# A change to a kernel

A Trainium2 kernel in raw Bass. Each change is traced through the code before it is run; then its result is given, and at the end why.

## The inputs

From the reference program:

~~~python
D_MODEL = 1024
BATCH = 1
SEQ = 512
DEPTH = 1
CHUNK = 64
CONV_WIDTH = 512
CONV_KERNEL = 31
RWKV_WIDTH = 512
RWKV_HEAD = 64
RWKV_HEADS = RWKV_WIDTH // RWKV_HEAD
LORA_W = 64
LORA_A = 64
LORA_G = 128
N_EXPERTS = 64
TOP_K = 8
N_GROUPS = 8
TOPK_GROUPS = 4
D_EXPERT = 256
D_SHARED = 256
ROUTED_SCALE = 2.5
EXPERT_BLOCK = 256
RMS_EPS = 1e-6
LN_EPS = 1e-5
GN_EPS = 64e-5
COL_CONV = 2 * CONV_WIDTH
COL_RWKV = 3 * RWKV_WIDTH + LORA_W + LORA_A + LORA_G
COL_GATE = 2 * D_MODEL
D_IN = COL_CONV + COL_RWKV + COL_GATE
kernel_name = 'hybrid_conv_rwkv7_moe_stream_encoder'
_drawn_inputs = setup_inputs
def setup_inputs(seed: int = 0) -> dict:
    key = jax.random.key(seed)
    keys = jax.random.split(key, 40)
    counter = [0]
    def nk():
        k = keys[counter[0]]
        counter[0] += 1
        return k
    def nrm(shape, scale):
        return jax.random.normal(nk(), shape, jnp.float32) * scale
    def gain(shape):
        return 1.0 + nrm(shape, 0.05)
    L, D, CW, RW = DEPTH, D_MODEL, CONV_WIDTH, RWKV_WIDTH
    return {
        'x': nrm((BATCH, SEQ, D), 1.0),
        'c': nrm((BATCH, D), 1.0),
        'w_ada': nrm((L, D, 6 * D), 0.5 * D ** -0.5),
        'b_ada': nrm((L, 6 * D), 0.02),
        'norm_mix_pre': gain((L, D)),
        'norm_mix_post': gain((L, D)),
        'norm_ffn_pre': gain((L, D)),
        'norm_ffn_post': gain((L, D)),
        'w_in': nrm((L, D, D_IN), D ** -0.5),
        'mu_shift': jax.random.uniform(nk(), (L, COL_RWKV), jnp.float32),
        'conv_w': nrm((L, CONV_KERNEL, CW), CONV_KERNEL ** -0.5),
        'conv_b': nrm((L, CW), 0.02),
        'conv_ln_g': gain((L, CW)),
        'conv_ln_b': nrm((L, CW), 0.02),
        'p_conv': nrm((L, CW, D), CW ** -0.5),
        'w0': nrm((L, RW), 1.0) - 1.5,
        'w2': nrm((L, LORA_W, RW), LORA_W ** -0.5),
        'a0': nrm((L, RW), 0.5),
        'a2': nrm((L, LORA_A, RW), 0.5 * LORA_A ** -0.5),
        'g2': nrm((L, LORA_G, RW), LORA_G ** -0.5),
        'k_k': 0.85 + nrm((L, RW), 0.05),
        'k_a': gain((L, RW)),
        'r_k': nrm((L, RWKV_HEADS, RWKV_HEAD), 0.1),
        'gn_g': gain((L, RW)),
        'gn_b': nrm((L, RW), 0.02),
        'p_rwkv': nrm((L, RW, D), RW ** -0.5),
        'w_o': nrm((L, D, D), D ** -0.5),
        'w_router': nrm((L, D, N_EXPERTS), D ** -0.5),
        'b_router': nrm((L, N_EXPERTS), 0.01),
        'we_gate': nrm((L, N_EXPERTS, D, D_EXPERT), D ** -0.5),
        'we_up': nrm((L, N_EXPERTS, D, D_EXPERT), D ** -0.5),
        'we_down': nrm((L, N_EXPERTS, D_EXPERT, D), D_EXPERT ** -0.5),
        'ws_gate': nrm((L, D, D_SHARED), D ** -0.5),
        'ws_up': nrm((L, D, D_SHARED), D ** -0.5),
        'ws_down': nrm((L, D_SHARED, D), D_SHARED ** -0.5),
    }
def setup_inputs(seed=0):
    import zlib
    import numpy as np
    out = dict(_drawn_inputs(seed))
    spreads = {}
    factors = {'norm_ffn_post': 4.123, 'conv_b': 2.874, 'conv_ln_b': 3.646, 'k_k': 3.247, 'gn_b': 5.184}
    for name, (base, spread) in spreads.items():
        noise = np.random.default_rng([zlib.crc32(name.encode()), seed]).standard_normal(out[name].shape)
        drawn = base * np.exp(spread * noise) if base else spread * noise
        out[name] = __import__('jax').numpy.asarray(drawn.astype(out[name].dtype))
    for name, factor in factors.items():
        out[name] = (out[name] * factor).astype(out[name].dtype)
    return out
~~~

## The kernel

This version passes the check below. Parts that the changes do not touch are left out, as marked.

~~~python
from contextlib import ExitStack
import concourse.bass as bass
from concourse import mybir
F32 = mybir.dt.float32
F32R = mybir.dt.float32r
BF16 = mybir.dt.bfloat16
I32 = mybir.dt.int32
U32 = mybir.dt.uint32
ALU = mybir.AluOpType
ACT = mybir.ActivationFunctionType
AX = mybir.AxisListType
P = 128
D = 1024
S = 512
# ... lines 15 to 25 left out
NE, NG, PER, TOPK, TOPG = 64, 8, 8, 8, 4
# ... lines 27 to 96 left out
def project(nc, w, keep, mix):
    with ExitStack() as stack:
# ... lines 99 to 263 left out
        def _(pe):
# ... lines 265 to 323 left out
            for n, (s, t) in enumerate(Z_TILES):
# ... lines 325 to 334 left out
                for k in range(KD):
# ... lines 336 to 338 left out
                    for i, (weights, h) in enumerate(((w_hi[:, n // 2 % 2, k, cs], h_hi), (w_hi[:, n // 2 % 2, k, cs], h_lo),
                                                      (w_lo[:, k, cs], h_hi))):
                        last = pe.matmul(pz[n % 3][:, :], weights, h[:, k, :],
# ... lines 342 to 436 left out
def rwkv(nc, w, keep, mix):
    with ExitStack() as stack:
# ... lines 439 to 730 left out
        def _(pe):
            pe.wait_ge(s_w, 48)
            pe.wait_ge(s_act, 2)
            for j, (weights, inputs) in enumerate(((loras[0:LORA_W, :], zr[0:LORA_W, 12, :]), (loras[LORA_W:P, :], zr[LORA_W:P, 12, :]),
                                                   (g2[:, :], zr[:, 13, :]))):
                for r in range(RT_):
                    if j:
                        pe.wait_ge(s_loraA, RT_ * (j - 1) + r + 1)
                    pe.matmul(bank(r), weights[:, r * P:(r + 1) * P], inputs, start=True, stop=True).then_inc(s_lora, 1)
# ... lines 740 to 767 left out
            def turn(source, dst, c):
# ... lines 769 to 771 left out
            def turn_k(c):
                if c:
                    pe.wait_ge(s_KVA, 2 * c)
                turn(k_, 2, c).then_inc(s_K, 1)
            def turn_v(c):
# ... lines 777 to 780 left out
                turn(v_, 3, c).then_inc(s_V, 1)
            def turn_b(c):
                pe.wait_ge(s_Bs, c + 1)
                pe.wait_ge(s_Y0A, c + 1)
                turn(aB, 3, c).then_inc(s_B, 1)
# ... lines 786 to 1137 left out
def merge(nc, w, keep, mix):
    with ExitStack() as stack:
# ... lines 1140 to 1159 left out
        s_y = m.sem("p3_rwkv_out")
# ... lines 1161 to 1202 left out
        def _(act):
# ... lines 1204 to 1214 left out
            for t in range(NT):
                act.wait_ge(s_o, 2 * t + 2)
                for half in range(2):
                    act.wait_ge(s_y, RT_)
# ... lines 1219 to 1235 left out
        def _(pe):
# ... lines 1237 to 1243 left out
            for j, (p_w, src, s_in, s_ready) in enumerate(((p_conv, co, s_pc, None), (p_rwkv, y, s_pr, s_y))):
# ... lines 1245 to 1269 left out
        def _(dve):
# ... lines 1271 to 1292 left out
            for r in range(RT_):
# ... lines 1294 to 1296 left out
                link(V.tensor_scalar(y[:, r, :], y[:, r, :], vcol("gn_g", r), vcol("gn_b", r), ALU.mult, ALU.add))
                link(V.tensor_tensor(y[:, r, :], y[:, r, :], mix.bonus[:, r, :], ALU.add))
                V.tensor_tensor(y[:, r, :], y[:, r, :], mix.gate_r[:, r, :], ALU.mult).then_inc(s_y, 1)
                if r < 3:
                    gate_product(3 + r)
            for n in range(6, 2 * KD):
                gate_product(n)
            dve.wait_ge(s_x, 16)
            for t in range(NT):
                dve.wait_ge(s_r, 2 * t + 1)
                gt, g2row, shift = keep.mod[:, 2 * D:3 * D], keep.mod[:, 4 * D:5 * D], keep.mod[:, 3 * D:4 * D]
                for half in range(2):
                    cs = slice(half * N, half * N + N)
                    link.sign(V.scalar_tensor_tensor(out=h2(t)[:, cs], in0=bank[(2 * t + half) % 4][:, :],
                                                     scalar=rstd[:, 0, t:t + 1], in1=gt[:, cs], op0=ALU.mult, op1=ALU.mult))
                link.wait()
                V.tensor_tensor(x[:, t, :], x[:, t, :], h2(t), ALU.add).then_inc(s_x1, 1)
                dve.wait_ge(s_r, 2 * t + 2)
                dve.wait_ge(s_x1, t + 1)
                link(V.scalar_tensor_tensor(out=h2(t), in0=x[:, t, :], scalar=rstd[:, 1, t:t + 1], in1=g2row,
                                            op0=ALU.mult, op1=ALU.mult))
                V.tensor_tensor(h2(t), h2(t), shift, ALU.add).then_inc(s_h2, 1)
MAXB = NE + S * TOPK // P - 1
NO_TOKEN, NO_ROW = 8 * S, 16 * S * TOPK
BIG = 1e30
def route(nc, w, keep, moe):
    with ExitStack() as stack:
        m = Memory(nc, stack)
        scratch = m.sb("scratch4", [P, 5 * D])
        spare = [0]
        def old(*shape):
            size = 1
            for n in shape:
                size *= n
            spare[0] += size
            assert spare[0] <= 5 * D
            flat = scratch[:, spare[0] - size:spare[0]]
            names = "abc"[:len(shape)]
            if len(shape) == 1:
                return flat
            return flat.rearrange("p (%s) -> p %s" % (" ".join(names), " ".join(names)), **dict(zip(names, shape)))
        h2 = moe.xg
        h2T = m.sb("h2T", [P, KD, S])
        br = m.sb("b_router", [P, NE])
        ws = m.sb("ws", [P, 2, KD, DE])
        sig, gu = m.sb("sig4", [P, 2, DE]), m.sb("gu4", [P, 2, DE])
        hT = m.sb("hT4", [P, 2, 2, P])
        E = [P, NT, NE]
        wsd, wr, g8 = old(2, D), old(KD, NE), old(NT, NG, 8)
        scores, biased, sel, gated, left, rank, resets = (old(NT, NE) for _ in range(7))
        gs, top4, top8 = (m.sb(n, [P, NT, 8]) for n in ("gs", "top4", "top8"))
        gleft = m.sb("gleft", [P, NT, NG])
        gmask = m.sb("gmask", [P, NT, NG])
        total, over = m.sb("total", [P, NT]), m.sb("over", [P, NT])
        toki, tokf, pi, pf = m.sb("toki", [P, NT], I32), m.sb("tokf", [P, 3, NT]), m.sb("pi", [P, 1], I32), m.sb("pf", [P, 1])
        iota_i = m.sb("iota_i", [P, S], I32)
        values = m.sb("table_values", [P, NT * NE, 3])
        colf, before = m.sb("colf4", [P, P]), m.sb("before", [P, P])
        cnt, more, ends, done_, part = (old(NE) for _ in range(5))
        bf = m.sb("bf", [P, 4])
        bank = [m.bank(f"d{i}") for i in range(8)]
        s_h, s_wr, s_ws = [m.sem(f"p4_h2_{t}_in") for t in range(NT)], m.sem("p4_router_in"), m.sem("p4_shared_in")
        s_io = m.sem("p4_iotas")
        s_t, s_tA, s_tV = m.sem("p4_h2_turned"), m.sem("p4_h2T_by_scalar"), m.sem("p4_h2T_by_vector")
        s_lg, s_sc = m.sem("p4_logits"), m.sem("p4_scores")
        s_sel, s_tri = m.sem("p4_selected"), m.sem("p4_before_mask")
        s_pos, s_blk, s_blkp = m.sem("p4_places"), m.sem("p4_blocks"), m.sem("p4_blocks_turned")
        s_s, s_sA, s_sV = m.sem("p4_shared_up"), m.sem("p4_shared_sigmoid"), m.sem("p4_shared_hidden")
        s_ht, s_htA = m.sem("p4_hidden_turned"), m.sem("p4_hiddenT")
        s_dn, s_dnA = m.sem("p4_shared_down"), m.sem("p4_shared_out")
        s_v = m.sem("p4_vector_chain")
        block = stack.enter_context(nc.Block())
        @block.sync
        def _(sp):
            for t in range(NT):
                sp.dma_start(h2[:, t, :], keep.h2_dram[t * P:(t + 1) * P, :]).then_inc(s_h[t], 16)
            sp.dma_start(wr[:, :, :], w["w_router"][0].rearrange("(k p) n -> p k n", p=P)).then_inc(s_wr, 16)
            sp.dma_start(br[:, :], w["b_router"][0].rearrange("(a n) -> a n", a=1).to_broadcast([P, NE])).then_inc(s_wr, 16)
            for j, name in enumerate(("ws_gate", "ws_up")):
                sp.dma_start(ws[:, j, :, :], w[name][0].rearrange("(k p) n -> p k n", p=P)).then_inc(s_ws, 16)
            sp.dma_start(wsd[:, :, :], w["ws_down"][0].rearrange("(k p) n -> p k n", p=P)).then_inc(s_ws, 16)
            for b in range(moe.RING):
                moe.load_gate_up(sp, b, b)
                moe.load_down(sp, b, b)
        @block.gpsimd
        def _(pool):
            pool.iota(toki[:, :], [[P, NT]], base=0, channel_multiplier=1).then_inc(s_io, 1)
            pool.iota(pi[:, :], [[0, 1]], base=0, channel_multiplier=1).then_inc(s_io, 1)
            pool.iota(iota_i[:, :], [[1, S]], base=0, channel_multiplier=0).then_inc(s_io, 1)
            pool.memset(resets[:, :, :], 1.0).then_inc(s_io, 1)
            pool.memset(moe.offsets[:, 0:1], float(NO_TOKEN)).then_inc(s_io, 1)
            pool.memset(moe.offsets[:, 1:2], float(NO_ROW)).then_inc(s_io, 1)
            pool.wait_ge(s_io, 6)
            pool.memset(resets[:, :, 0:1], 0.0).then_inc(s_io, 1)
        @block.scalar
        def _(act):
            for t in range(NT):
                act.wait_ge(s_t, 2 * t + 1)
                act.activation(h2T[:, 0:4, t * P:(t + 1) * P], bank[0][:, :].rearrange("p (k s) -> p k s", k=4),
                               ACT.Copy).then_inc(s_tA, 1)
            act.wait_ge(s_lg, 1)
            act.activation(scores[:, :, :], bank[2][:, 0:NT * NE].rearrange("p (t e) -> p t e", t=NT),
                           ACT.Sigmoid).then_inc(s_sc, 1)
            def sigmoid(t):
                act.wait_ge(s_s, t + 1)
                if t >= 2:
                    act.wait_ge(s_sV, t - 1)
                act.activation(sig[:, t % 2, :], bank[4 + t % 2][:, 0:DE], ACT.Sigmoid).then_inc(s_sA, 1)
            sigmoid(0)
            for t in range(NT):
                if t < NT - 1:
                    sigmoid(t + 1)
                act.wait_ge(s_ht, t + 1)
                if t >= 2:
                    act.wait_ge(s_dn, t - 1)
                act.activation(hT[:, t % 2, :, :], bank[3][:, 0:2 * P].rearrange("p (k s) -> p k s", k=2),
                               ACT.Copy).then_inc(s_htA, 1)
                act.wait_ge(s_dn, t + 1)
                for half in range(2):
                    act.activation(moe.shared[:, t, half * N:half * N + N], bank[6 + half][:, :], ACT.Copy).then_inc(s_dnA, 1)
        @block.tensor
        def _(pe):
            for t in range(NT):
                pe.wait_ge(s_h[t], 16)
                for half in range(2):
                    if t:
                        pe.wait_ge((s_tA, s_tV)[half], t)
                    for k in range(4):
                        c0 = (half * 4 + k) * P
                        mm = pe.transpose(bank[half][:, k * P:(k + 1) * P], h2[:, t, c0:c0 + P], keep.ident[:, :])
                    mm.then_inc(s_t, 1)
            pe.wait_ge(s_wr, 32)
            pe.wait_ge(s_tA, NT)
            pe.wait_ge(s_tV, NT)
            for t in range(NT):
                for k in range(KD):
                    mm = pe.matmul(bank[2][:, t * NE:(t + 1) * NE], h2T[:, k, t * P:(t + 1) * P], wr[:, k, :],
                                   start=(k == 0), stop=(k == KD - 1))
            mm.then_inc(s_lg, 1)
            pe.wait_ge(s_ws, 48)
            def shared_up(t):
                if t >= 2:
                    pe.wait_ge(s_sV, t - 1)
                for k in range(KD):
                    mm = pe.matmul(bank[4 + t % 2][:, :], h2T[:, k, t * P:(t + 1) * P], ws[:, :, k, :],
                                   start=(k == 0), stop=(k == KD - 1))
                mm.then_inc(s_s, 1)
            def shared_down(t):
                pe.wait_ge(s_sV, t + 1)
                if t:
                    pe.wait_ge(s_htA, t)
                for k in range(2):
                    mm = pe.transpose(bank[3][:, k * P:(k + 1) * P], gu[:, t % 2, k * P:(k + 1) * P], keep.ident[:, :])
                mm.then_inc(s_ht, 1)
                pe.wait_ge(s_htA, t + 1)
                if t:
                    pe.wait_ge(s_dnA, 2 * t)
                for half in range(2):
                    for k in range(2):
                        mm = pe.matmul(bank[6 + half][:, :], hT[:, t % 2, k, :], wsd[:, k, half * N:half * N + N],
                                       start=(k == 0), stop=(k == 1))
                mm.then_inc(s_dn, 1)
            def places():
                pe.wait_ge(s_sel, 1)
                pe.wait_ge(s_tri, 1)
                for t in range(NT):
                    for u in range(t + 1):
                        pe.matmul(bank[0][:, t * NE:(t + 1) * NE], before[:, :] if u == t else keep.ones[:, :], sel[:, u, :],
                                  start=(u == 0), stop=(u == t))
                for u in range(NT):
                    mm = pe.matmul(bank[1][:, 0:NE], keep.ones[:, :], sel[:, u, :], start=(u == 0), stop=(u == NT - 1))
# ... lines 1468 to 1482 left out
        def _(dve):
# ... lines 1484 to 1541 left out
            for t in range(NT):
                link.sign(V.tensor_scalar(values[:, t * NE:(t + 1) * NE, 0], gated[:, t, :], over[:, t:t + 1], SCALE, ALU.mult, ALU.mult))
                link.sign(V.tensor_scalar(values[:, t * NE:(t + 1) * NE, 1], sel[:, t, :], 0.0, tokf[:, 1, t:t + 1], ALU.mult, ALU.add))
# ... lines 1545 to 1547 left out
            for t in range(NT):
                link.sign(V.tensor_scalar(values[:, t * NE:(t + 1) * NE, 2], rank[:, t, :], tokf[:, 2, t:t + 1], None, ALU.add))
# ... lines 1550 to 1558 left out
            link.sign(V.tensor_tensor(moe.place[:, :, :], left[:, :, :],
                                      bank[0][:, 0:NT * NE].rearrange("p (t e) -> p t e", t=NT), ALU.add))
            link(V.tensor_copy(cnt[:, :], bank[1][:, 0:NE]))
# ... lines 1562 to 1565 left out
            link(V.tensor_tensor_scan(ends[:, :], keep.ones[:, 0:NE], more[:, :], float(NE), ALU.mult, ALU.add))
            link(V.tensor_copy(moe.n_blocks[0:1, :], ends[0:1, NE - 1:NE]))
# ... lines 1568 to 1572 left out
            link(V.tensor_scalar(bf[:, 3:4], bf[:, 3:4], float(1 - NE), float(P), ALU.add, ALU.mult))
            link(V.tensor_scalar(bf[:, 2:3], bf[:, 2:3], float(NE - 1), None, ALU.min))
            link(V.tensor_scalar(part[:, 0:1], pf[:, :], float(NE), None, ALU.is_lt))
# ... lines 1576 to 1583 left out
def plan_experts(nc, m, w, keep, moe):
    moe.RING = 4
    with ExitStack() as first_use:
        raw = Memory(nc, first_use)
        gate_up = [moe.x1] + [raw.sb(f"gate_up{i}", [P, NT, D]) for i in range(1, moe.RING)]
    low = [moe.low0] + [m.sb(f"gate_up_low{i}", [P, 2, KD, DE], F32R) for i in range(1, moe.RING)]
    moe.gate_up = [t[:, :, :].rearrange("p a d -> p (a d)").rearrange("p (j k n) -> p j k n", j=2, k=KD) for t in gate_up]
    moe.low = low
    moe.down = m.sb("down_ring", [P, moe.RING, 2, D])
    moe.place = m.sb("place", [P, NT, NE])
    moe.parts = m.sb("table_parts", [P, NT, NE, 3, 3], BF16)
    moe.iota = m.sb("iota", [P, S])
    moe.xg = m.sb("xg", [P, 4, D])
    moe.blocks = m.sb("blocks", [1, 2, P], I32)
    moe.n_blocks = m.sb("n_blocks", [1, 1], I32)
    moe.offsets = m.sb("offsets", [P, 2])
    moe.s_gate_up = [m.sem(f"expert_gate_up{i}_in") for i in range(moe.RING)]
    moe.s_down = [m.sem(f"expert_down{i}_in") for i in range(moe.RING)]
    moe.rows = nc.dram_tensor("expert_rows", (S * TOPK, D), F32, kind="Internal").ap()
    halves = [w["we_gate"][0].rearrange("e (p k) n -> e p k n", k=KD), w["we_up"][0].rearrange("e (p k) n -> e p k n", k=KD)]
    last = w["we_down"][0].rearrange("e (p k) n -> e p k n", k=2)
    def of(part, expert):
        return part[expert] if isinstance(expert, int) else part[bass.ds(expert, 1)].rearrange("a p k n -> (a p) k n")
    def load_gate_up(engine, expert, slot):
        for j, part in enumerate(halves):
            engine.dma_start(moe.gate_up[slot][:, j, :, :], of(part, expert)).then_inc(moe.s_gate_up[slot], 16)
    def load_down(engine, expert, slot):
        engine.dma_start(moe.down[:, slot, :, :], of(last, expert)).then_inc(moe.s_down[slot], 16)
    moe.load_gate_up, moe.load_down = load_gate_up, load_down
def experts(nc, w, keep, moe):
    with ExitStack() as stack:
        m = Memory(nc, stack)
        RING = moe.RING
        hot = m.sb("hot", [P, 2, NT, P], BF16)
        column = m.sb("column", [P, 2, NT, 9], BF16)
        number = m.sb("number", [P, 4, 3])
        tokens = m.sb("tokens", [P, 4, 1], U32)
        row_ids = m.sb("row_ids", [P, 4, 1], U32)
        x_hi, x_lo = m.sb("x_hi", [P, 2, KD, P], F32R), m.sb("x_lo", [P, 2, KD, P], F32R)
        w_hi = m.sb("gate_up_high", [P, 2, 2, KD, DE], F32R)
        sig = m.sb("sig5", [P, 2, DE])
        hid = m.sb("hid", [P, 2, DE])
        hT = m.sb("hT5", [P, 2, 2, P])
        y = m.sb("y5", [P, 2, D])
        carrier = m.sb("carrier", [1, 2])
        px = [m.bank(f"px{i}") for i in range(2)]
        pgu = [m.bank(f"p_gate_up{i}") for i in range(2)]
        py = [m.bank(f"py{i}") for i in range(2)]
        ph, pid = m.bank("ph"), m.bank("pid")
        s_gather, s_scatter = m.sem("p5_gather_may_start"), m.sem("p5_scatter_may_start")
        s_hot = m.sem("p5_one_hot")
        s_hi, s_lo = m.sem("p5_weights_high"), m.sem("p5_weights_low")
        s_id = m.sem("p5_numbers_product")
        s_sum = m.sem("p5_numbers_whole")
        s_num, s_rows = m.sem("p5_token_numbers"), m.sem("p5_row_numbers")
        s_xg = [m.sem(f"p5_gathered{i}") for i in range(4)]
        s_x = m.sem("p5_x_turned")
        s_xhi, s_xlo = m.sem("p5_x_high"), m.sem("p5_x_low")
        s_gu = m.sem("p5_gate_up")
        s_sig, s_t, s_hid = m.sem("p5_sigmoid"), m.sem("p5_silu"), m.sem("p5_hidden")
        s_h, s_hA = m.sem("p5_hidden_turned"), m.sem("p5_hiddenT")
        s_y, s_yA, s_yV = m.sem("p5_down"), m.sem("p5_y_by_scalar"), m.sem("p5_y_by_vector")
        s_x1 = m.sem("p5_x1_in")
        s_out = [m.sem(f"p5_scattered{i}") for i in range(2)]
        block = stack.enter_context(nc.Block())
        MAIN = NE - 4
        STEPS = (MAXB + 3) // 4 * 4
        PIECES = 4
        def exact(ap):
            return ap.bitcast(F32)
        def piece(i):
            return slice(i * KD // PIECES, (i + 1) * KD // PIECES)
        def steps(engine, stages, last=None):
            most = max(lead for lead, _ in stages)
            for i in range(-most, 4):
                for lead, code in stages:
                    if i + lead >= 0 and (i >= 0 or i + lead < lead):
                        code(i + lead, i + lead, True)
            with engine.Fori(1, MAIN // 4) as turn:
                for u in range(4):
                    for lead, code in stages:
                        code(4 * turn + (u + lead), u + lead, True)
            count = engine.value_load(moe.n_blocks[0:1, 0:1], min_val=NE, max_val=MAXB)
            with engine.Fori(MAIN // 4, STEPS // 4) as turn:
                with engine.If(4 * turn < count):
                    for u in range(4):
                        for lead, code in stages:
                            with engine.If(4 * turn + (u + lead) < count):
                                code(4 * turn + (u + lead), u + lead, False)
                                if last is not None and lead == 0:
                                    last(4 * turn + u, u)
        def split_of(engine, semaphore, b, i):
            engine.wait_ge(semaphore, PIECES * b + (i + 1))
        def taken(engine, semaphore, b, back):
            if isinstance(b, int) and b < back:
                return
            engine.wait_ge(semaphore, b - back + 1)
        def slot_done(engine, semaphores, b, u, per):
            if isinstance(b, int):
                engine.wait_ge(semaphores[b % 4], per * (b // 4 + 1))
            else:
                engine.wait_ge(semaphores[u % 4], per // 4 * b + (per - per // 4 * (u % 4)))
        def scattered(engine, b, u):
            if isinstance(b, int):
                engine.wait_ge(s_out[b % 2], 16 * (b // 2 + 1))
            else:
                engine.wait_ge(s_out[u % 2], 8 * b + (16 - 8 * (u % 2)))
        def left(engine, b, u):
            if isinstance(b, int) and b < 2:
                return
            scattered(engine, b - 2, u % 2)
        @block.sync
        def _(sp):
            with sp.Fori(1, NE // RING) as turn:
                for u in range(RING):
                    sp.wait_ge(s_gu, RING * turn + (u - RING + 1))
                    moe.load_gate_up(sp, RING * turn + u, u)
                    sp.wait_ge(s_y, RING * turn + (u - RING + 1))
                    moe.load_down(sp, RING * turn + u, u)
            count = sp.value_load(moe.n_blocks[0:1, 0:1], min_val=NE, max_val=MAXB)
            with sp.Fori(NE // RING, STEPS // RING) as turn:
                with sp.If(RING * turn < count):
                    for u in range(RING):
                        with sp.If(RING * turn + u < count):
                            expert = sp.value_load(moe.blocks[0:1, 0, bass.ds(RING * turn + u, 1)], min_val=0, max_val=NE - 1)
                            sp.wait_ge(s_gu, RING * turn + (u - RING + 1))
                            moe.load_gate_up(sp, expert, u)
                            sp.wait_ge(s_y, RING * turn + (u - RING + 1))
                            moe.load_down(sp, expert, u)
            sp.wait_ge(s_y, count)
            sp.dma_start(moe.x1[:, :, :], keep.x1_dram.rearrange("(t p) d -> p t d", p=P)).then_inc(s_x1, 16)
            sp.wait_ge(s_x1, 16)
        @block.gpsimd
        def _(pool):
            last_token, last_row = pool.to_reg(S - 1), pool.to_reg(S * TOPK - 1)
            def carry_wait(semaphore, b, place):
                taken(pool, semaphore, b, 1)
                nc.gpsimd.tensor_tensor(carrier[0:1, place:place + 1], moe.offsets[0:1, 0:1], moe.offsets[0:1, 0:1],
                                        ALU.add).then_inc(semaphore, 1)
            def gather(b, u, first):
                pool.wait_ge(s_num, b + 1)
                taken(pool, s_x, b, 4)
                carry_wait(s_gather, b, 0)
                pool.indirect_dma_start(moe.xg[:, u % 4, :], None, keep.h2_dram,
                                        bass.IndirectOffsetOnAxis(tokens[:, u % 4, 0:1], 0),
                                        bounds_check=last_token, oob_is_err=False).then_inc(s_xg[u % 4], 16)
            def scatter(b, u, first):
                pool.wait_ge(s_rows, b + 1)
                pool.wait_ge(s_yA, b + 1)
                pool.wait_ge(s_yV, b + 1)
                carry_wait(s_scatter, b, 1)
                pool.indirect_dma_start(moe.rows, bass.IndirectOffsetOnAxis(row_ids[:, u % 4, 0:1], 0), y[:, u % 2, :], None,
                                        bounds_check=last_row, oob_is_err=False).then_inc(s_out[u % 2], 16)
            steps(pool, [(4, gather), (0, scatter)], lambda b, u: scattered(pool, b, u))
        @block.scalar
        def _(act):
            def high(i):
                def code(b, u, first):
                    if i == 0:
                        slot_done(act, moe.s_gate_up, b, u, 32)
                        taken(act, s_gu, b, 2)
                    act.activation(w_hi[:, u % 2, :, piece(i), :], moe.gate_up[u % RING][:, :, piece(i), :], ACT.Copy).then_inc(s_hi, 1)
                return code
            def sigmoid(b, u, first):
                act.wait_ge(s_gu, b + 1)
                taken(act, s_hid, b, 2)
                act.activation(sig[:, u % 2, :], pgu[u % 2][:, 0:DE], ACT.Sigmoid).then_inc(s_sig, 1)
            def x_high(b, u, first):
                act.wait_ge(s_x, b + 1)
                taken(act, s_gu, b, 2)
                for half in range(2):
                    act.activation(x_hi[:, u % 2, 4 * half:4 * half + 4, :], px[half][:, :].rearrange("p (k s) -> p k s", k=4),
                                   ACT.Copy).then_inc(s_xhi, 1)
            def hiddenT(b, u, first):
                act.wait_ge(s_h, b + 1)
                taken(act, s_y, b, 2)
                act.activation(hT[:, u % 2, :, :], ph[:, 0:2 * P].rearrange("p (k s) -> p k s", k=2), ACT.Copy).then_inc(s_hA, 1)
            def y_half(b, u, first):
                act.wait_ge(s_y, b + 1)
                left(act, b, u)
                act.activation(y[:, u % 2, 0:N], py[0][:, :], ACT.Copy).then_inc(s_yA, 1)
            steps(act, [(2, high(0)), (2, high(1)), (0, hiddenT), (2, high(2)), (2, high(3)), (1, sigmoid), (2, x_high), (0, y_half)])
        @block.tensor
        def _(pe):
            def gate_up(part):
                def code(b, u, first):
                    if part == 0:
                        pe.wait_ge(s_xlo, 2 * b + 2)
                        taken(pe, s_hid, b, 2)
                    for i in range(part * PIECES // 2, (part + 1) * PIECES // 2):
                        split_of(pe, s_hi, b, i)
                        split_of(pe, s_lo, b, i)
                        for k in range(i * KD // PIECES, (i + 1) * KD // PIECES):
                            for n, (x, weights) in enumerate(((x_hi, w_hi[:, u % 2, :, k, :]), (x_lo, w_hi[:, u % 2, :, k, :]),
                                                              (x_hi, moe.low[u % RING][:, :, k, :]))):
                                mm = pe.matmul(pgu[u % 2][:, :], x[:, u % 2, k, :], weights, start=(k == 0 and n == 0),
                                               stop=(k == KD - 1 and n == 2))
                    if part == 1:
                        mm.then_inc(s_gu, 1)
                return code
            def turn_x(b, u, first):
                slot_done(pe, s_xg, b, u, 16)
                if not (isinstance(b, int) and b == 0):
                    pe.wait_ge(s_xlo, 2 * b)
                rows = moe.xg[:, u % 4, :].rearrange("p (d k) -> p k d", k=KD)
                for k in range(KD):
                    mm = pe.transpose(px[k // 4][:, (k % 4) * P:(k % 4 + 1) * P], rows[:, k, :], keep.ident[:, :])
                mm.then_inc(s_x, 1)
            def turn_hidden(b, u, first):
                pe.wait_ge(s_hid, b + 1)
                taken(pe, s_hA, b, 1)
                rows = hid[:, u % 2, :].rearrange("p (d k) -> p k d", k=2)
                for k in range(2):
                    mm = pe.transpose(ph[:, k * P:(k + 1) * P], rows[:, k, :], keep.ident[:, :])
                mm.then_inc(s_h, 1)
            def numbers(b, u, first):
                pe.wait_ge(s_hot, b + 1)
                taken(pe, s_num, b, 1)
                for t in range(NT):
                    mm = pe.matmul(pid[:, 0:9], hot[:, u % 2, t, :], column[:, u % 2, t, :], start=(t == 0), stop=(t == NT - 1))
                mm.then_inc(s_id, 1)
            def down(b, u, first):
                pe.wait_ge(s_hA, b + 1)
                taken(pe, s_yA, b, 1)
                taken(pe, s_yV, b, 1)
                slot_done(pe, moe.s_down, b, u, 16)
                weights = moe.down[:, u % RING, :, :]
                for half in range(2):
                    for k in range(2):
                        mm = pe.matmul(py[half][:, :], hT[:, u % 2, k, :], weights[:, k, half * N:half * N + N],
                                       start=(k == 0), stop=(k == 1))
                mm.then_inc(s_y, 1)
            steps(pe, [(1, gate_up(0)), (0, turn_hidden), (1, gate_up(1)), (2, turn_x), (4, numbers), (0, down)])
        @block.vector
        def _(dve):
            V = nc.vector
# ... lines 1820 to 1823 left out
            def hidden(b, u, first):
                dve.wait_ge(s_gu, b + 1)
# ... lines 1826 to 1828 left out
            def low(i):
                def code(b, u, first):
                    split_of(dve, s_hi, b, i)
                    V.tensor_tensor(moe.low[u % RING][:, :, piece(i), :], moe.gate_up[u % RING][:, :, piece(i), :],
# ... lines 1833 to 1849 left out
            def places(b, u, first):
                expert, start = b, 0
                if not first:
                    expert = dve.value_load(moe.blocks[0:1, 0, bass.ds(b, 1)], min_val=0, max_val=NE - 1)
# ... lines 1854 to 1859 left out
            def y_half(b, u, first):
                dve.wait_ge(s_y, b + 1)
# ... lines 1862 to 1865 left out
def combine(nc, w, keep, moe, out):
    with ExitStack() as stack:
# ... lines 1868 to 1880 left out
        s_y, s_gt = m.sem("p6_y"), m.sem("p6_y_gated")
# ... lines 1882 to 1885 left out
        expert_rows = moe.rows.rearrange("(t p j) d -> t p j d", p=P, j=TOPK)
# ... lines 1887 to 1919 left out
        def _(act):
            link = Link(act, s_a)
            for t in range(NT):
                act.wait_ge(s_y, 2 * t + 1)
# ... lines 1924 to 1928 left out
                act.wait_ge(s_y, 2 * t + 2)
# ... lines 1930 to 1932 left out
        def _(dve):
# ... lines 1934 to 1943 left out
            def add(t, half):
                dve.wait_ge(s_tree, trees[1])
                dve.wait_ge(s_sum, 2 * t + half + 1)
                V.tensor_tensor(y[:, t, cols(half)], rows[:, t, H, cols(half)], bank[2 * t + half][:, :], ALU.add).then_inc(s_y, 1)
            def gated(t, half):
                dve.wait_ge(s_y, 2 * t + half + 1)
# ... lines 1950 to 2000 left out
        moe = Names()
        moe.shared = m.sb("shared", [P, NT, D])
        with ExitStack() as first_use:
            moe.x1 = Memory(nc, first_use).sb("x1_again", [P, NT, D])
        moe.low0 = m.sb("gate_up_low0", [P, 2, KD, DE], F32R)
# ... lines 2006 to 2029 left out
~~~

## The check

Each version is built for the chip and then run in the instruction-level simulator with its race detector on. The run must end, and the outputs must be finite and agree with the reference within bounds. A version can fail by a data race, a semaphore race, a deadlock, NaN or inf, wrong values, a read of memory that it has not written, or a refusal by the build. The simulator fills memory that was never written with NaN and refuses most reads of bytes that still belong to an earlier tile.

## Change 1, to the kernel above

~~~diff
--- before.py
+++ after.py
@@ -1733,7 +1733,7 @@
                 pool.wait_ge(s_yV, b + 1)
                 carry_wait(s_scatter, b, 1)
                 pool.indirect_dma_start(moe.rows, bass.IndirectOffsetOnAxis(row_ids[:, u % 4, 0:1], 0), y[:, u % 2, :], None,
-                                        bounds_check=last_row, oob_is_err=False).then_inc(s_out[u % 2], 16)
+                                        bounds_check=last_row, oob_is_err=False, compute_op=ALU.add).then_inc(s_out[u % 2], 16)
             steps(pool, [(4, gather), (0, scatter)], lambda b, u: scattered(pool, b, u))
         @block.scalar
         def _(act):
~~~

### Trace

1. The diff has one hunk, in `scatter` on the GpSimd queue of `experts`. It adds `compute_op=ALU.add` to the indirect DMA from `y[:, u % 2, :]` (SBUF, 128 × 1024 fp32) to `moe.rows` (DRAM, `(S * TOPK, D)` = 4096 × 1024 fp32). Indices still come from `row_ids[:, u % 4, 0:1]`, the bound is `last_row` = 4095, and the increment is `s_out[u % 2]` by 16. No wait, bank or shape changes.

2. Is the operand legal on this queue? The DMA is issued by `pool.indirect_dma_start`. The Trainium skill, "DMA: Bandwidth & Descriptors", gives per-element accumulate to the software descriptor path on GpSimd only, and it describes an indirect scatter with accumulate-add. Both sides are `F32`, so no cast is involved, and there is no transpose. Queue, dtype and form fit what the page permits.

3. What new access appears? The same page says an accumulating DMA reads its destination and writes it afterwards. Each in-bounds row r becomes old `moe.rows[r]` plus a partition of `y`. Before the change the scatter only wrote `moe.rows`. Now it also reads it.

4. Who writes `moe.rows` before that read? It is declared as `moe.rows = nc.dram_tensor("expert_rows", (S * TOPK, D), F32, kind="Internal").ap()`, which is not an input, and `plan_experts` issues no write to it. In `route` the memsets go to `resets` and `moe.offsets`, and the DMAs go to `h2`, `wr`, `br`, `ws`, `wsd` and the weight rings. In `experts` the sync queue loads weights and `moe.x1`, and `gather` writes `moe.xg`. The printed uses of `moe.rows` are the declaration, the scatter, and the view `expert_rows` in `combine`, which runs later. The scatter is the sole printed writer.

5. Trips by hand. `steps(pool, [(4, gather), (0, scatter)], ...)` has `most` = 4.
- For i = -4 to -1 only `gather` runs, for blocks 0 to 3.
- At i = 0, `gather` runs for block 4. Then `scatter` for b = 0 waits `s_rows` ≥ 1, `s_yA` ≥ 1 and `s_yV` ≥ 1, reads `y[:, 0, :]` and `row_ids[:, 0]`, and raises `s_out[0]` to 16.
- b = 1 uses `y[:, 1, :]` and `s_out[1]`.
- In the middle, b = 31 (turn 7, u = 3) uses slot 1 and `row_ids[:, 3]`.
- `MAIN` = 60, so the first `Fori` ends at b = 59.
- `MAXB` = 64 + 32 − 1 = 95 and `STEPS` = 96, so the last scatter is b = count − 1, at most 94.

With 4096 routed rows over 64 experts, about 64 per expert, the early blocks carry in-bounds rows. No earlier scatter exists at b = 0, so the old value of each such row has never been written.

6. What does the sum hold? The simulator fills unwritten memory with NaN, and NaN plus a finite `y` is NaN in all 1024 columns. `combine` views the tensor as `"(t p j) d -> t p j d"` with `j=TOPK`, one row per token and choice, so each row is meant to be hit once. A second hit would add to NaN and leave NaN. The refusal for bytes of an earlier tile does not fit, since `expert_rows` is its own named DRAM tensor.

7. Does it reach the output? `add` in `combine` computes `y` from `rows[:, t, H, cols(half)]` plus a bank. The load of `rows` from `expert_rows` is left out. The printed view makes the eight rows of every token the data of this phase, and all eight are NaN.

8. Do two scatters in flight now conflict? Scatter b uses `s_out[b % 2]`. `left(act, b, u)` holds `y_half` of b until scatter b − 2 is complete (b = 2 waits `s_out[0]` ≥ 16), and scatter b waits `s_yA` ≥ b + 1. Only b − 1 and b overlap, as they did as plain writes, and step 6 gives them distinct rows. Padding lanes carry `NO_ROW` = 16 · 4096 = 65536, above 4095, and `oob_is_err=False` covers them. The skill's warning about repeated indices and lost additions needs a shared row. The lines that form `row_ids` are left out.

9. Semaphores and neighbours. The increment stays 16 per scatter, so `scattered` is unchanged: b = 31, u = 3 needs 8 · 31 + 8 = 256 = 16 · 16 on `s_out[1]`. `carry_wait(s_scatter, b, 1)` before the DMA is untouched, and no on-chip space is added.

10. Weighing. The form is legal, the counts hold, and the overlap in step 8 touches separate rows. The fault that is certain on every schedule is the accumulate onto never-written `expert_rows`, from the first scatters onward. A direct report of an unwritten read is the rival label, but the stated fill for unwritten memory is NaN. The forecast is NaN in the expert rows and from there in the output.

Verdict before the run: it produces NaN or inf (chance of passing: 4 in 100).

### Result

The version produced NaN or inf.

~~~text
NonfiniteError: expert_rows has 524288 nan elements, 100%
~~~

## Trying a fix

Steps 4 to 6 found it: `expert_rows` in the message is the tensor behind `moe.rows`, read by the accumulate before any write. 524288 elements, 100%, are NaN. The repair must zero all 4096 rows before the first scatter.

~~~diff
--- before.py
+++ after.py
@@ -1358,4 +1358,5 @@
         s_h, s_wr, s_ws = [m.sem(f"p4_h2_{t}_in") for t in range(NT)], m.sem("p4_router_in"), m.sem("p4_shared_in")
         s_io = m.sem("p4_iotas")
+        s_blank, s_clear = m.sem("p4_zeros"), m.sem("p4_rows_cleared")
         s_t, s_tA, s_tV = m.sem("p4_h2_turned"), m.sem("p4_h2T_by_scalar"), m.sem("p4_h2T_by_vector")
         s_lg, s_sc = m.sem("p4_logits"), m.sem("p4_scores")
@@ -1379,4 +1380,7 @@
                 moe.load_gate_up(sp, b, b)
                 moe.load_down(sp, b, b)
+            sp.wait_ge(s_blank, 1)
+            for i in range(TOPK):
+                sp.dma_start(moe.rows[i * S:(i + 1) * S, :].rearrange("(t p) d -> p t d", p=P), moe.shared[:, :, :]).then_inc(s_clear, 16)
         @block.gpsimd
         def _(pool):
@@ -1389,4 +1393,6 @@
             pool.wait_ge(s_io, 6)
             pool.memset(resets[:, :, 0:1], 0.0).then_inc(s_io, 1)
+            pool.memset(moe.shared[:, :, :], 0.0).then_inc(s_blank, 1)
+            pool.wait_ge(s_clear, 16 * TOPK)
         @block.scalar
         def _(act):
@@ -1413,4 +1419,5 @@
                                ACT.Copy).then_inc(s_htA, 1)
                 act.wait_ge(s_dn, t + 1)
+                act.wait_ge(s_clear, 16 * TOPK)
                 for half in range(2):
                     act.activation(moe.shared[:, t, half * N:half * N + N], bank[6 + half][:, :], ACT.Copy).then_inc(s_dnA, 1)
~~~

Eight DMAs of 512 rows zero all 4096 rows from `moe.shared`, idle until ScalarE fills it. ScalarE and GpSimd both wait for 8 · 16 = 128, so neither the source nor the first scatter races. No SBUF is added, only two semaphores. The remaining risk is two adjacent accumulating scatters judged as overlapping, or a left-out earlier use of `moe.shared`. Zero plus `y` restores the old values. Chance of passing: 77 in 100.

The patched version passed the check.

The run confirms that `expert_rows`, cleared through `moe.shared`, can take the accumulate; the patched version was not run on a chip. It cures the fault and keeps `compute_op=ALU.add`. It adds order: GpSimd and ScalarE wait in `route` for all eight DMAs. ScalarE needs that wait only before its first write to `moe.shared`; the later three are redundant. That `moe.shared` is idle until then was partly a guess at left-out lines.

## Why change 1 failed

The Trainium skill, "DMA: Bandwidth & Descriptors", gives the fact that decides the case: an accumulating DMA reads its destination before it writes it. An `Internal` DRAM tensor starts unwritten, so the bytes of such a destination need an earlier, completed write. The plain scatter needed no such write before the change, since it overwrote each row and read none.

A chip would be harmed too (not run): no printed line of the failing version clears `expert_rows`, so each row would hold its earlier DRAM contents plus `y`, wrong wherever those are not zero.

The trace in hindsight. Steps 3, 4 and 6 decided it, and they hold. Step 7 rested on the left-out load in `combine`. Steps 5, 6 and 8 took in-bounds, distinct rows and `NO_ROW` padding from the `combine` view and a constant, while the lines forming `row_ids` are left out; the patched version passed with the accumulate and the overlap of step 8 in place, which fits them. The first result settles the doubt in step 10: the unwritten DRAM surfaced as NaN, not as a refused read. The build also accepted the accumulate on the GpSimd queue, as step 2 expected.

To carry over. When a DMA gains an accumulate, its destination becomes an input: find the line that writes those bytes before the first such DMA, and the wait that shows the write is complete, above all for an `Internal` DRAM tensor.
